# A change to a kernel

A Trainium2 kernel in raw Bass. Each change is traced through the code before it is run; then its result is given, and at the end why.

## The inputs

From the reference program:

~~~python
D_MODEL = 1024
BATCH = 1
SEQ = 256
DEPTH = 2
CHUNK = 64
N_MEM = 256
NORM_EPS = 1e-6
NEG_BIG = -1e30
GATE_CLIP = 60.0
MIX_WIDTH = D_MODEL
POOL_WIDTH = MIX_WIDTH // 2
POOL_WINDOWS = (2, 4, 8, 16)
POOL_GROUPS = len(POOL_WINDOWS)
POOL_GROUP_DIM = POOL_WIDTH // POOL_GROUPS
REC_WIDTH = MIX_WIDTH - POOL_WIDTH
REC_EXPAND = 128
REC_HEADS = REC_WIDTH // REC_EXPAND
REC_HEAD_DIM = REC_WIDTH // REC_HEADS
ATT_HEADS = 16
ATT_HEAD_DIM = MIX_WIDTH // ATT_HEADS
BAND_CHUNKS = 8
BAND = (BAND_CHUNKS + 1) * CHUNK
REL_CLIP = 256
MEM_HEADS = 4
MEM_HEAD_DIM = D_MODEL // MEM_HEADS
FF_DIM = 4 * D_MODEL
N_EVEN = (DEPTH + 1) // 2
N_ODD = DEPTH // 2
N_A_LAYERS = DEPTH // 2
N_B_LAYERS = DEPTH - N_A_LAYERS
HEAD_DIM = 64
SB_HEADS = D_MODEL // HEAD_DIM
SWA_Q_HEADS = D_MODEL // HEAD_DIM
SWA_KV_HEADS = 4
SWA_GROUP = SWA_Q_HEADS // SWA_KV_HEADS
WINDOW = 128
Q_BLOCK = 128
D_FF = 2816
ROPE_THETA = 10000.0
RMS_EPS = 1e-6
FFN_RES_SCALE = 0.5
def setup_inputs(seed=0):
    out = dict(first_inputs(seed))
    for name, value in second_inputs(seed + 1).items():
        if name != "x":
            out[name + "_2"] = value
    return out
def setup_inputs(seed=0):
    import zlib
    import numpy as np
    out = dict(_drawn_inputs(seed))
    spreads = {}
    factors = {'rec_out_gain': 2.774,
     'rel_bias': 4.163,
     'ffn1_norm_2': 8.0,
     'mix_norm_2': 8.0,
     'ffn2_norm_2': 8.0,
     'kv_norm_2': 8.0,
     'swa_sinks_2': 200.0,
     'final_norm_2': 23.749}
    for name, (base, spread) in spreads.items():
        noise = np.random.default_rng([zlib.crc32(name.encode()), seed]).standard_normal(out[name].shape)
        drawn = base * np.exp(spread * noise) if base else spread * noise
        out[name] = __import__('jax').numpy.asarray(drawn.astype(out[name].dtype))
    for name, factor in factors.items():
        out[name] = (out[name] * factor).astype(out[name].dtype)
    return out
~~~

## The kernel

This version passes the check below. Parts that the changes do not touch are left out, as marked.

~~~python
from contextlib import ExitStack
import numpy as np
import concourse.bass as bass
from concourse import mybir
P = 128
S = 256
TB = S // P
D = 1024
KT = D // P
CH = 256
RAW = 3
RING = 3
AHEAD = RING - 1
EPS = 1e-6
NEG = -1e30
LOWEST = -3e38
REL = 256
FF = 4096
DFF = 2816
LEVELS = (64, 32, 16, 8, 4, 2, 1)
POOL_WINDOWS = (2, 4, 8, 16)
GATE_CLIP = 60.0
N_NORMS = 24
WARM_START, WARM_POST, WARM_ADD, WARM_BLOCK = 20, 26, 10, 3
class Counts:
    def __init__(self, norm, rms, xn, turned, x, y, chunk, copied, hid, hid_hi, up, head, ctx, rot):
        self.norm, self.rms, self.xn, self.turned, self.x, self.y = norm, rms, xn, turned, x, y
        self.chunk, self.copied = chunk, copied
        self.hid, self.hid_hi, self.up, self.head, self.ctx, self.rot = hid, hid_hi, up, head, ctx, rot
def constants():
    i = np.arange(P)
    t = {}
    t["ident"] = np.eye(P)
    t["after"] = (i[:, None] > i[None, :])
    t["upto"] = (i[:, None] <= i[None, :])
    span, pair = [], []
    for m in LEVELS:
        half = (i // m) % 2
        mid = (i // (2 * m)) * 2 * m + m - 1
        tau, tok = i[:, None], i[None, :]
        right = (half[None, :] == 1) & (tau > mid[None, :]) & (tau <= tok)
        left = (half[None, :] == 0) & (tau > tok) & (tau <= mid[None, :])
        span.append(right | left)
        same = (i[:, None] // (2 * m)) == (i[None, :] // (2 * m))
        pair.append(same & (half[:, None] == 0) & (half[None, :] == 1))
    t["span"] = np.concatenate(span, 1)
    t["pair"] = np.concatenate(pair, 1)
    tok = np.arange(S)
    pool = []
    for w in POOL_WINDOWS:
        for b in range(TB):
            tau = b * P + i[:, None]
            inside = (tau <= tok[None, :]) & (tau > tok[None, :] - w)
            count = np.minimum(tok + 1, w).astype(np.float32)[None, :]
            pool.append(inside / count - (tau == tok[None, :]))
    t["pool"] = np.concatenate(pool, 1)
    q = tok.reshape(TB, P)
    band, swa = [], []
    for b in range(TB):
        qq = q[b][:, None]
        kk = tok[None, :]
        seen = slice(0, (b + 1) * P)
        band.append(np.where(kk // 64 <= qq // 64, 0.0, NEG)[:, seen])
        swa.append(np.where((qq - kk >= 0) & (qq - kk < 128), 0.0, NEG)[:, seen])
    t["band"] = np.concatenate(band, 1)
    t["swa"] = np.concatenate(swa, 1)
    t["strict"] = (i[:, None] < i[None, :])
    half = 32
    freq = np.float32(10000.0) ** (-np.arange(half, dtype=np.float32) / np.float32(half))
    ang = tok.astype(np.float32)[None, :] * freq[:, None].astype(np.float32)
    t["cos"] = np.tile(np.cos(ang), (4, 1))
    t["sin"] = np.tile(np.sin(ang), (4, 1))
    turn = np.zeros((P, P))
    for d in range(P):
        if d % 64 < half:
            turn[d + half, d] = -1.0
        else:
            turn[d - half, d] = 1.0
    t["turn"] = turn
    t["low"] = np.concatenate([np.eye(64), np.zeros((64, 64))], 0) @ np.concatenate([np.eye(64), np.eye(64)], 1)
    t["high"] = np.concatenate([np.zeros((64, 64)), np.eye(64)], 0) @ np.concatenate([np.eye(64), np.eye(64)], 1)
    t["flip"] = 8.0 * np.eye(P)[::-1]
    t["ones"] = np.ones((P, P))
    return {k: np.ascontiguousarray(v, dtype=np.float32) for k, v in t.items()}
def build(nc, a, out):
    f32 = mybir.dt.float32
    f32r = mybir.dt.float32r
    bf16 = mybir.dt.bfloat16
    i32 = mybir.dt.int32
    ACT = mybir.ActivationFunctionType
    ALU = mybir.AluOpType
    X = mybir.AxisListType.X
    ctx = ExitStack()
    def sb(name, shape, dt=f32):
        return ctx.enter_context(nc.sbuf_tensor(name, shape, dt))
    def sem(name):
        return ctx.enter_context(nc.semaphore(name))
    with ctx:
# ... lines 99 to 110 left out
        ident = sb("ident", [P, P])
        zeros = sb("zeros", [P, 512], bf16)
        stat = sb("stat", [P, 8, 2 * N_NORMS])
        eps = sb("eps", [P, 3])
        arena = sb("arena", [P, 15872])
        Y = ctx.enter_context(nc.psum_tensor("Y", [P, 4, 512], f32))
        C = ctx.enter_context(nc.psum_tensor("C", [P, 4, 512], f32))
        used = [0]
        def room(cols, start=None):
            at = used[0] if start is None else start
            used[0] = at + cols
            assert used[0] <= 15872
            return arena[:, at:at + cols]
        def tiles(ap, n):
            return ap.rearrange("p (a b) -> p a b", a=n)
# ... lines 126 to 129 left out
        both = [tiles(room(4 * S), 4) for _ in range(2)]
# ... lines 131 to 152 left out
        SEEN = 3 * P
# ... lines 154 to 216 left out
        probs_used = sem("probs_used")
        sink_ready = sem("sink_ready")
        ctx_hi, ctx_lo = sem("ctx_hi"), sem("ctx_lo")
# ... lines 220 to 230 left out
        def weight(name, l):
            return a[name] if l is None else a[name][l]
        def col(name, l, c, off=0):
            first = c * CH + off
            return weight(name, l).rearrange("(k p) n -> p k n", p=P)[:, :, bass.ds(first, CH)]
        def row(name, l, r, off=0):
            return weight(name, l)[bass.ds(r * CH + off, CH), :].rearrange("(k p) n -> p k n", p=P)
# ... lines 238 to 242 left out
        def mem_q(l):
            return [("w_mem_q", l, c, "T", "at") for c in range(4)]
        def mem_k(l):
            return [("w_mem_kv", l, c, "T", "mem") for c in range(4)]
        def mem_v(l):
            return [("w_mem_kv", l, 4 + c, "N", "mem") for c in range(4)]
        def halves(t, c):
            return t[:, 2 * c:2 * c + 2, :]
        def wide(t, c):
            return t[:, :, c * CH:(c + 1) * CH]
# ... lines 253 to 273 left out
        for l in range(2):
# ... lines 275 to 277 left out
            else:
                net += [("norm", "at", "double"), ("q_cols", q_cols, q_to), ("softmax", "swa", 16),
                        ("rows", "swa_w_o_2", 0)]
            net += [("add", 1.0), ("norm", "at"), ("swiglu", "ffn2", l), ("add", 0.5)]
# ... lines 282 to 284 left out
        N_REL, N_GLU = FF // CH, DFF // CH
# ... lines 286 to 313 left out
        before, so_far = [], dict(norm=0, rms=0, xn=0, turned=0, x=0, y=0, chunk=0, copied=0, hid=0,
                                  hid_hi=0, up=0, head=0, ctx=0, rot=0)
# ... lines 316 to 319 left out
        N_CHUNKS = so_far["chunk"]
        def glu_turns(n):
            return (N_GLU - 1) // 2 - (n + 3 * N_GLU == N_CHUNKS)
# ... lines 323 to 328 left out
        def behind_post(at):
            return Counts(at.norm + 1, at.rms + 1, at.xn, at.turned, at.x + 2, at.y, at.chunk, at.copied, at.hid,
                          at.hid_hi, at.up, at.head, at.ctx, at.rot)
        def rows_of(kind):
            return ((0, S), (S, 2 * S)) if kind == "mem" else ((0, P), (P, SEEN))
        def ctx_bank(kind, i):
            if kind == "mem":
                return Y[:, i, :] if i < 2 else C[:, i - 2, :]
            return Y[:, i % 2, 0:S] if i < 6 else C[:, i - 6, 0:S]
        block = ctx.enter_context(nc.Block())
        @block.sync
        def _(sp):
            def load(src, slot, at, first=False):
                if not first:
                    sp.wait_ge(lo_split, at - RAW + 1)
                sp.dma_start(raw[:, slot, :].rearrange("p (k n) -> p k n", k=src.shape[1]), src) \
                    .then_inc(loaded[slot], 16)
# ... lines 346 to 348 left out
            for s, at in before:
                n = at.chunk
                if s[0] in ("cols", "even_cols", "q_cols", "kv_cols", "meanwhile"):
                    for i, (name, l, c, _, _) in enumerate(s[1]):
                        load(col(name, l, c), (n + i) % RAW, n + i, n + i < RAW)
                        if s[0] == "even_cols" and i == RAW:
                            sp.dma_start(mem_x, a["mem"][0].rearrange("(b p) d -> p b d", p=P)).then_inc(mem_in, 16)
                elif s[0] == "rows":
# ... lines 357 to 384 left out
        def _(pool):
            for i, factor in enumerate((1, 4, -4)):
                nc.gpsimd.memset(eps[:, i:i + 1], factor * EPS)
            nc.gpsimd.memset(zeros[:], 0.0).then_inc(setup, 1)
            pool.dma_start(ident[:], a["ident"]).then_inc(ident_in, 16)
            for s, at in before:
                if s[0] in ("norm", "post", "even_cols", "meanwhile") and at.norm > 0:
                    for i in range(at.norm, at.norm + (2 if s[0] == "meanwhile" else 1)):
                        if i >= 2:
                            pool.wait_ge(*gain_done[i - 2])
                        pool.dma_start(gain[:, i % 2, :], gain_rows[i].partition_broadcast(P)).then_inc(gains_in[i % 2], 16)
                if s[0] == "even_cols":
# ... lines 397 to 401 left out
                    for to, src in ((og, a["rec_out_gain"][0].partition_broadcast(P)),
# ... lines 403 to 405 left out
                        pool.dma_start(to, src).then_inc(even_in, 16)
                elif s[0] == "cols" and s[1] is qkv_cols:
                    pool.wait_ge(x_ready, at.x)
                    pool.dma_start(mask, a["band"]).then_inc(band_in, 16)
                    pool.dma_start(flip_c, a["flip"]).then_inc(band_in, 16)
                elif s[0] == "cols" and s[1] is stick_cols:
                    pool.wait_ge(x_ready, at.x)
                    for to, src in ((mask[:, 0:P], a["strict"]), (after_s, a["after"]), (ones_s, a["ones"])):
                        pool.dma_start(to, src).then_inc(stick_in, 16)
                elif s[0] == "kv_cols":
                    pool.wait_ge(x_ready, at.x)
                    for to, src in ((rope[:, 0, :], a["cos"]), (rope[:, 1, :], a["sin"]), (turn_c, a["turn"]),
                                    (low_c, a["low"]), (high_c, a["high"]), (mask, a["swa"]),
                                    (sinks[:, 0:16], a["swa_sinks_2"][0].partition_broadcast(P))):
                        pool.dma_start(to, src).then_inc(swa_in, 16)
                elif s[0] == "softmax" and s[1] == "band":
                    table = a["rel_reversed"]
                    for p in range(8):
# ... lines 424 to 440 left out
        def _(act):
            seq = [0]
            def again(ins):
                seq[0] += 1
                ins.then_inc(act_seq, 1)
                act.wait_ge(act_seq, seq[0])
            def exp_and_ln():
                nc.scalar.preload_act_table_set("natural_log_exp_and_others")
            def hi(n, t=None):
                if n >= N_CHUNKS:
                    return
                step = (lambda k, v: v) if t is None else (lambda k, v: t * k + v)
                act.wait_ge(loaded[n % RAW], step(6 // RAW * 16, 16 * (n // RAW + 1)))
                if n >= RING:
                    act.wait_ge(chunk_done, step(6, n - RING + 1))
                nc.scalar.activation(w_hi[:, n % RING, :], raw[:, n % RAW, :], ACT.Copy).then_inc(hi_split, 1)
            def guess(src, b, at):
                j = 2 * at.rms + b
                nc.scalar.activation(xn[:, b, :], src, ACT.Square, accum_out=stat[:, 0, j:j + 1]).then_inc(squared, 1)
                act.wait_ge(squared, j + 1)
                ln = nc.scalar.activation(stat[:, 1, j:j + 1], stat[:, 0, j:j + 1], ACT.Ln, bias=eps[:, 1:2], scale=4.0 / D)
                nc.scalar.activation(stat[:, 3, j:j + 1], stat[:, 0, j:j + 1], ACT.Identity, bias=eps[:, 2:3], scale=-4.0 / D)
                again(ln)
                nc.scalar.activation(stat[:, 2, j:j + 1], stat[:, 1, j:j + 1], ACT.Exp, scale=-0.5).then_inc(guessed, 1)
            def norm_guess(to, at, behind_rows=False):
                for b in range(TB):
                    if behind_rows and b == 1:
                        hi(at.chunk - 1 + AHEAD)
                    if to == "mem":
                        act.wait_ge(mem_in, 16)
                    elif at.x == 0:
                        act.wait_ge(tokens_in[b], 16)
                    else:
                        act.wait_ge(x_ready, at.x - 1 + b)
                    guess(mem_x[:, b, :] if to == "mem" else x[:, b, :], b, at)
            def norm_hi(to, at, banks):
                for b in range(TB):
                    for h in range(2):
                        act.wait_ge(xt_ready, at.turned + 2 * b + h + 1)
                        nc.scalar.activation((mem_h if to == "mem" else at_h)[:, 4 * h:4 * h + 4, b * P:(b + 1) * P],
                                             tiles(banks[:, 2 * b + h, :], 4), ACT.Copy).then_inc(at_hi, 1)
# ... lines 482 to 496 left out
            def post(at, behind_rows):
                for b in range(TB):
                    if b == 0:
                        act.wait_ge(y_ready, at.y)
                    else:
                        if behind_rows:
                            hi(at.chunk - 1 + AHEAD)
                        act.wait_ge(chunk_done, at.chunk)
                    guess(Y[:, 2 * b:2 * b + 2, :], b, at)
            def copied(i, specs, to, at):
                act.wait_ge(chunk_done, at.chunk + i + 1)
                f = ACT.Silu if specs is even_cols and i < 2 else ACT.Copy
                size = 64 ** -0.5 if specs is stick_cols and specs[i][2] < 4 else 1.0
                nc.scalar.activation(to[i], tiles(C[:, i % 4, :], 2), f, scale=size).then_inc(cols_copied, 1)
            def meanwhile(specs, to, at, behind_rows):
                then = behind_post(at)
                post(at, behind_rows)
                for i in range(len(specs)):
                    hi(at.chunk + i + AHEAD)
                    if i == len(specs) - 1:
                        norm_hi("at", then, Y)
                    copied(i, specs, to, at)
                    if i == 0:
                        norm_guess("at", then)
            def cols(specs, to, at):
                for i in range(len(specs)):
                    hi(at.chunk + i + AHEAD)
                    copied(i, specs, to, at)
            def rows(at, first):
                for i in range(first, 3):
                    hi(at.chunk + i + AHEAD)
            def relu_ff(at):
                n = at.chunk
                def units(j, t=None):
                    step = (lambda v: v) if t is None else (lambda v: t * 3 + v)
                    up = n if j == 0 else n + 2 * j - 1
                    act.wait_ge(chunk_done, up + 1 if t is None else t * 6 + (up + 1))
                    nc.scalar.activation(relu[j % 3], C[:, j % 3, :], ACT.Relu).then_inc(cols_copied, 1)
                    act.wait_ge(cols_copied, step(at.copied + j + 1))
                    nc.scalar.activation(full[j % 3], relu[j % 3], ACT.Square)
                    nc.scalar.activation(hid_h[:, j % 3, :], relu[j % 3], ACT.Square).then_inc(hid_hi, 1)
# ... lines 538 to 547 left out
                def gate(j, t=None):
                    step = (lambda k, v: v) if t is None else (lambda k, v: t * k + v)
                    act.wait_ge(chunk_done, step(6, (n if j == 0 else n + 3 * j - 1) + 1))
                    nc.scalar.activation(relu[j % 2], C[:, 2 * (j % 2), :], ACT.Silu).then_inc(cols_copied, 1)
# ... lines 552 to 554 left out
                def three(j, t=None):
                    b = n + 2 + 3 * j + AHEAD
                    hi(b, t)
                    gate(j + 1, t)
                    hi(b + 1, t)
                    hi(b + 2, t)
# ... lines 561 to 567 left out
            def contexts(i, at, kind):
                if kind == "stick":
                    act.wait_ge(weights_used, 2 * i + 2)
                else:
                    act.wait_ge(probs_used, at.head + (i + 1 if kind == "mem" else 2 * i + 2))
                if kind == "mem":
                    nc.scalar.activation(at_h[:, 2 * i:2 * i + 2, :], tiles(ctx_bank(kind, i), 2), ACT.Copy).then_inc(ctx_hi, 1)
                else:
                    nc.scalar.activation(at_h[:, i, :], ctx_bank(kind, i), ACT.Copy).then_inc(ctx_hi, 1)
            def softmax(kind, heads, at):
                h0 = at.head
                for i in range(heads + 4):
                    if i < heads:
# ... lines 581 to 583 left out
                        for b, (first, end) in enumerate(rows_of(kind)):
                            j = 2 * i + b
                            src, size = (C[:, i % 2, :], 0.0625) if kind == "mem" else (sc[i % 2], 1.0)
                            last = nc.scalar.activation(pr[i % 3][:, first:end], src[:, first:end], ACT.Exp,
                                                        bias=a_stat[:, 0, j:j + 1], scale=size, accum_out=a_stat[:, 1, j:j + 1])
                        if kind == "swa":
                            last = nc.scalar.activation(a_stat[:, 3, 2 * i:2 * i + 2], a_stat[:, 0, 2 * i:2 * i + 2], ACT.Exp,
                                                        bias=sinks[:, i:i + 1])
                        last.then_inc(probs_ready, 1)
                    if 2 <= i < heads + 2:
# ... lines 594 to 598 left out
                        nc.scalar.activation(pT[k % 2][:, 0:width], C[:, 2 + k % 2, 0:width], ACT.Copy).then_inc(probs_copied, 1)
                    if i >= 3 and (kind == "mem" or i % 2 == 0) and i - 3 < heads:
                        contexts(i - 3 if kind == "mem" else (i - 3) // 2, at, kind)
            def stick(at):
                for i in range(16 + 5):
# ... lines 604 to 611 left out
                    if 3 <= i < 16 + 3:
                        w = pT[(i - 3) % 3][:, 0:SEEN]
                        act.wait_ge(suffix_added, i - 2)
                        nc.scalar.activation(w, w, ACT.Exp).then_inc(weights_ready, 1)
                    if i >= 5 and i % 2 == 1:
                        contexts((i - 5) // 2, at, "stick")
            def even_cols_(specs, to, at):
# ... lines 619 to 701 left out
        def _(dve):
            V = nc.vector
            seq = [0]
            def again(ins):
                seq[0] += 1
                ins.then_inc(dve_seq, 1)
                dve.wait_ge(dve_seq, seq[0])
            def lo(n, t=None):
                if n >= N_CHUNKS:
                    return
                dve.wait_ge(hi_split, n + 1 if t is None else t * 6 + (n + 1))
                V.tensor_tensor(w_lo[:, n % RING, :], raw[:, n % RAW, :], w_hi[:, n % RING, :].bitcast(f32),
                                ALU.subtract).then_inc(lo_split, 1)
            def newton(guess, mean, scratch):
                again(V.tensor_tensor(scratch[0], guess, guess, ALU.mult))
                again(V.tensor_tensor(scratch[0], scratch[0], mean, ALU.mult))
                again(V.tensor_scalar(scratch[1], scratch[0], -0.5, 1.5, ALU.mult, ALU.add))
                again(V.tensor_tensor(scratch[2], guess, scratch[1], ALU.mult))
            def rms(b, at):
                j = 2 * at.rms + b
                guess, v4, part, r = (stat[:, k, j:j + 1] for k in (2, 3, 4, 6))
                dve.wait_ge(guessed, j + 1)
                again(V.scalar_tensor_tensor(part, guess, v4, guess, ALU.mult, ALU.mult))
                again(V.scalar_tensor_tensor(r, part, 3.0, guess, ALU.add, ALU.mult))
            def scaled(src, b, at, same=False):
                j = 2 * at.rms + b
                if same:
                    j -= 2
                else:
                    rms(b, at)
                if at.norm == 0:
                    dve.wait_ge(first_gain_in, 16)
                else:
                    dve.wait_ge(gains_in[at.norm % 2], 16 * ((at.norm + 1) // 2))
                return V.scalar_tensor_tensor(xn[:, b, :], src, stat[:, 6, j:j + 1], gain[:, at.norm % 2, :], ALU.mult, ALU.mult)
            def norm_scale(to, at):
                for b in range(TB):
                    src = mem_x[:, b, :] if to == "mem" else x[:, b, :]
                    scaled(src, b, at, to == "same").then_inc(xn_ready, 1)
            def norm_lo(to, at, banks):
                h, l = (mem_h, mem_l) if to == "mem" else (at_h, at_l)
                for b in range(TB):
                    for k in range(2):
                        dve.wait_ge(at_hi, at.turned + 2 * b + k + 1)
                        part = (slice(None), slice(4 * k, 4 * k + 4), slice(b * P, (b + 1) * P))
                        V.tensor_tensor(l[part], tiles(banks[:, 2 * b + k, :], 4), h[part].bitcast(f32),
                                        ALU.subtract).then_inc(at_lo, 1)
# ... lines 749 to 762 left out
            def post(at, behind_lo=False):
                for b in range(TB):
                    if behind_lo and b == 1:
                        lo(at.chunk - 1 + AHEAD)
                    again(scaled(Y[:, 2 * b:2 * b + 2, :].rearrange(flat), b, at))
                    V.tensor_tensor(x[:, b, :], x[:, b, :], xn[:, b, :], ALU.add).then_inc(x_ready, 1)
            def meanwhile(n, at):
                then = behind_post(at)
                post(at, True)
                for i in range(n):
                    lo(at.chunk + i + AHEAD)
                    if i == 0:
                        norm_scale("at", then)
                    if i == n - 1:
                        norm_lo("at", then, Y)
            def add(factor, at):
                for b in range(TB):
                    if b == 0:
                        dve.wait_ge(y_ready, at.y)
                    else:
                        dve.wait_ge(chunk_done, at.chunk)
                    V.scalar_tensor_tensor(x[:, b, :], Y[:, 2 * b:2 * b + 2, :].rearrange(flat), factor, x[:, b, :],
                                           ALU.mult, ALU.add).then_inc(x_ready, 1)
            def cols(first, n, at):
                for i in range(first, n):
                    lo(at.chunk + i + AHEAD)
            def relu_ff(at):
                n = at.chunk
                def units(j, t=None):
                    dve.wait_ge(hid_hi, at.hid_hi + j + 1 if t is None else t * 3 + (at.hid_hi + j + 1))
                    V.tensor_tensor(hid_l[:, j % 3, :], full[j % 3], hid_h[:, j % 3, :].bitcast(f32),
                                    ALU.subtract).then_inc(hid_lo, 1)
# ... lines 795 to 803 left out
                def units(j, t=None):
                    step = (lambda k, v: v) if t is None else (lambda k, v: t * k + v)
                    dve.wait_ge(chunk_done, step(6, (n if j == 0 else n + 3 * j - 1) + 2))
                    dve.wait_ge(cols_copied, step(2, at.copied + j + 1))
                    up = C[:, 2 * (j % 2) + 1, :]
                    V.tensor_tensor(full[j % 2], up, relu[j % 2], ALU.mult)
                    V.tensor_tensor(hid_h[:, j % 2, :], up, relu[j % 2], ALU.mult).then_inc(up_used, 1)
                    dve.wait_ge(up_used, step(2, at.up + j + 1))
                    V.tensor_tensor(hid_l[:, j % 2, :], full[j % 2], hid_h[:, j % 2, :].bitcast(f32),
                                    ALU.subtract).then_inc(hid_lo, 1)
# ... lines 814 to 816 left out
                def three(j, t=None):
                    b = n + 2 + 3 * j + AHEAD
                    lo(b, t)
                    lo(b + 1, t)
                    units(j + 1, t)
                    lo(b + 2, t)
# ... lines 823 to 828 left out
            def contexts(i, at, kind):
                dve.wait_ge(ctx_hi, at.ctx + i + 1)
                if kind == "mem":
                    V.tensor_tensor(at_l[:, 2 * i:2 * i + 2, :], tiles(ctx_bank(kind, i), 2),
                                    at_h[:, 2 * i:2 * i + 2, :].bitcast(f32), ALU.subtract).then_inc(ctx_lo, 1)
                else:
                    V.tensor_tensor(at_l[:, i, :], ctx_bank(kind, i), at_h[:, i, :].bitcast(f32),
                                    ALU.subtract).then_inc(ctx_lo, 1)
            def softmax(kind, heads, at):
                h0 = at.head
                rows = rows_of(kind)
                for i in range(heads + 5):
                    if i < heads:
# ... lines 842 to 853 left out
                        dve.wait_ge(scores_scaled, h0 + i + 1)
                        if kind == "swa":
                            V.tensor_scalar(a_stat[:, 0, two], a_stat[:, 4, two], -1.0, sinks[:, 16 + i:17 + i], ALU.mult,
                                            ALU.min).then_inc(scores_max, 1)
# ... lines 858 to 860 left out
                    if 1 <= i <= heads:
                        k = i - 1
                        two = slice(2 * k, 2 * k + 2)
                        dve.wait_ge(probs_ready, h0 + k + 1)
                        if kind == "swa":
                            again(V.tensor_tensor(a_stat[:, 1, two], a_stat[:, 1, two], a_stat[:, 3, two], ALU.add))
                        again(V.reciprocal(a_stat[:, 2, two], a_stat[:, 1, two]))
# ... lines 868 to 870 left out
                        last.then_inc(probs_scaled, 1)
                    if i >= 4 and (kind == "mem" or i % 2 == 1) and i - 4 < heads:
                        contexts(i - 4 if kind == "mem" else (i - 4) // 2, at, kind)
            def rope_(t, c, done):
                cos, sin = (rope[:, i:i + 1, :].broadcast_to([P, 2, S]) for i in range(2))
                dve.wait_ge(turned, done + c + 1)
                if c >= 1:
                    dve.wait_ge(rotated, done + c)
                V.tensor_tensor(tiles(rot[0], 2), halves(t, c), cos, ALU.mult)
                again(V.tensor_tensor(tiles(rot[1], 2), tiles(Y[:, c, :], 2), sin, ALU.mult))
                V.tensor_tensor(halves(t, c), tiles(rot[0], 2), tiles(rot[1], 2), ALU.add).then_inc(rotated, 1)
            def rope_keys(at):
                dve.wait_ge(swa_in, 16 * 7)
                V.tensor_scalar(sinks[:, 16:32], sinks[:, 0:16], -1.0, None, ALU.mult).then_inc(sink_ready, 1)
                rope_(kT, 0, at.rot - 1)
            def q_cols_(n, at):
                for i in range(n):
                    lo(at.chunk + i + AHEAD)
                    if i >= 1:
                        rope_(qT, i - 1, at.rot)
                rope_(qT, n - 1, at.rot)
                dve.wait_ge(sink_ready, 1)
            def stick(at):
                for i in range(16 + 6):
# ... lines 895 to 904 left out
                    if 2 <= i < 16 + 2:
# ... lines 906 to 909 left out
                        V.tensor_tensor(pT[h % 3][:, 0:SEEN], C[:, 2 + h % 2, 0:SEEN], bias[h % 2][:, 0:SEEN],
                                        ALU.add).then_inc(suffix_added, 1)
                    if i >= 6 and i % 2 == 0:
                        contexts((i - 6) // 2, at, "stick")
            def even_cols_(n, at):
# ... lines 915 to 1028 left out
        def _(pe):
            mm = nc.tensor.matmul
            def split_ready(n, t=None):
                pe.wait_ge(lo_split, n + 1 if t is None else t * 6 + (n + 1))
            def col_chunk(n, kind, h, l, bank, t=None, split=None):
# ... lines 1034 to 1037 left out
                for i in range(2):
# ... lines 1039 to 1044 left out
                        passes = [((h[:, k, part], wh[:, k, :]), (h[:, k, part], wl[:, k, :]), (l[:, k, part], wh[:, k, :]))
                                  for k in range(KT)]
                    order = [(k, j) for k in range(KT) for j in range(3)]
                    if split is not None:
                        order = [(k, j) for j in ((0, 2, 1) if kind == "T" else (0, 1, 2)) for k in range(KT)]
                    for step, (k, j) in enumerate(order):
                        if split is not None and step % 4 == 0 and (kind == "N" or i == 0) and step // KT != 1:
                            pe.wait_ge(at_hi if step < KT else at_lo, split + (2 * i if kind == "N" else 2) + k // 4 + 1)
                        last = mm(to, *passes[k][j], start=step == 0, stop=step == 3 * KT - 1)
                last.then_inc(chunk_done, 1)
            def row_chunk(n, h, l, first, end, t=None, blocks=range(TB)):
                split_ready(n, t)
                wh, wl = (w[:, n % RING, :].rearrange("p (k c) -> p k c", k=2) for w in (w_hi, w_lo))
                for b in blocks:
                    for k in range(2):
                        part = slice(b * P, (b + 1) * P)
                        for still, moving, j in ((h[k], wh, 0), (h[k], wl, 1), (l[k], wh, 2)):
                            for half in range(2):
                                last = mm(Y[:, 2 * b + half, :], still[:, part], moving[:, k, half * 512:(half + 1) * 512],
                                          start=first and k == 0 and j == 0, stop=end and k == 1 and j == 2)
                    if b == 1:
                        last.then_inc(chunk_done, 1)
                    elif end:
                        last.then_inc(y_ready, 1)
            def cols(specs, at, some=None):
                for i in range(len(specs)) if some is None else some:
                    kind, src = specs[i][3:]
                    if i >= 4:
                        pe.wait_ge(cols_copied, at.copied + i - 3)
                    h, l = (mem_h, mem_l) if src == "mem" else (at_h, at_l)
                    col_chunk(at.chunk + i, kind, h, l, i % 4, split=at.turned - 4 if src == "at" and i == 0 else None)
            def meanwhile(specs, at):
                n = len(specs)
                pe.wait_ge(cols_copied, at.copied)
                cols(specs, at, range(n - 1))
                norm(behind_post(at), Y)
                cols(specs, at, range(n - 1, n))
            def rows(at, some, of=None):
                def chunk(r, blocks=range(TB)):
                    row_chunk(at.chunk + r, [at_h[:, 2 * r + k, :] for k in range(2)], [at_l[:, 2 * r + k, :] for k in range(2)],
                              r == 0, r == 3, blocks=blocks)
                for r in some:
                    if of is not None:
                        pe.wait_ge(ctx_lo, at.ctx + (r - 3 if of == "mem" else 2 * r - 6))
                    if r < 2:
                        chunk(r)
                if 3 in some:
                    for b in range(TB):
                        for r in (2, 3):
                            chunk(r, [b])
            def norm(at, banks, doubled=False, warm=False):
                for b in range(TB):
                    if doubled and b == 1:
                        pe.wait_ge(kdup_copied, 1)
                    elif warm and b == 1:
                        stay_warm(WARM_BLOCK)
                    pe.wait_ge(xn_ready, at.xn + b + 1)
                    for h in range(2):
                        for k in range(4):
                            last = nc.tensor.transpose(banks[:, 2 * b + h, k * P:(k + 1) * P],
                                                       xn[:, b, (4 * h + k) * P:(4 * h + k + 1) * P], ident[:])
                        last.then_inc(xt_ready, 1)
            def stay_warm(n):
                for _ in range(n):
                    mm(C[:, 3, :], zeros[:, 0:P], zeros[:], start=True, stop=True)
            def clear_y(at):
                pe.wait_ge(x_ready, at.x)
                if at.rot > 0:
                    pe.wait_ge(rotated, at.rot)
                for i in range(4):
                    mm(Y[:, i, :], zeros[:, 0:P], zeros[:], start=True, stop=False)
            def hidden(slot):
                return [[t[:, slot, k * S:(k + 1) * S] for k in range(2)] for t in (hid_h, hid_l)]
            def relu_ff(at):
                n = at.chunk
                def up(j, t=None):
                    col_chunk(n + 2 * j - 1, "T", at_h, at_l, j % 3, t)
                def down(j, t=None, end=False):
                    pe.wait_ge(hid_lo, at.hid + j + 1 if t is None else t * 3 + (at.hid + j + 1))
                    row_chunk(n + 2 * N_REL - 1 if end else n + 2 * j + 2, *hidden(j % 3), False, end, t)
                col_chunk(n, "T", at_h, at_l, 0, split=at.turned - 4)
                with nc.tensor.Fori(0, (N_REL - 1) // 3) as t:
                    for j in range(3):
                        up(j + 1, t)
                        down(j, t)
                down(N_REL - 1, end=True)
            def swiglu(at, same):
                n = at.chunk
                def gate_up(j, t=None):
                    col_chunk(n + 3 * j - 1, "T", at_h, at_l, 2 * (j % 2), t)
                    col_chunk(n + 3 * j, "T", at_h, at_l, 2 * (j % 2) + 1, t)
                def down(j, t=None, end=False):
                    pe.wait_ge(hid_lo, at.hid + j + 1 if t is None else t * 2 + (at.hid + j + 1))
                    row_chunk(n + 3 * N_GLU - 1 if end else n + 3 * j + 4, *hidden(j % 2), False, end, t)
                col_chunk(n, "T", at_h, at_l, 0, split=at.turned - 4)
                if same:
                    clear_y(at)
                col_chunk(n + 1, "T", at_h, at_l, 1)
                with nc.tensor.Fori(0, (N_GLU - 1) // 2) as t:
                    for j in range(2):
                        gate_up(j + 1, t)
                        down(j, t)
                down(N_GLU - 1, end=True)
            def half_of(t, h):
                return t[64 * (h % 2):64 * (h % 2) + 64, h // 2, :]
            def context(i, values, weights, used):
                to = ctx_bank("pair", i // 2)[64 * (i % 2):64 * (i % 2) + 64, :]
                mm(to, values(0), weights[:, 0:S], start=True, stop=False)
                mm(to[:, P:S], values(1), weights[:, S:SEEN], start=False, stop=True).then_inc(used, 1)
            def softmax(kind, heads, at):
                h0 = at.head
                pe.wait_ge(cols_copied, at.copied)
                if kind == "band":
                    pe.wait_ge(band_in, 32)
                for i in range(heads + 3):
                    if i < heads:
                        if i >= 2:
                            pe.wait_ge(probs_ready if kind == "mem" else scores_scaled, h0 + i - 1)
                        if kind == "swa" and i % 4 == 0:
                            pe.wait_ge(rotated, at.rot - 3 + i // 4)
                        if kind == "band" and i % 2 == 0:
                            pe.wait_ge(bias_in[i // 2 % 2], 16 * (i // 4 + 1))
                        for b, (first, end) in enumerate(rows_of(kind)):
                            q, keys = slice(b * P, (b + 1) * P), slice(0, end - first)
                            to = C[:, i % 2, first:end]
                            if kind == "mem":
                                for k in range(2):
                                    last = mm(to, qT[:, 2 * i + k, q], mem_kT[:, 2 * i + k, :], start=k == 0, stop=k == 1)
                            elif kind == "band":
                                mm(to, half_of(qT, i)[:, q], half_of(kT, i)[:, keys], start=True, stop=False)
                                some = bias[i // 2 % 2][:, i % 2 * S + (1 - b) * P:i % 2 * S + S]
                                last = mm(to, flip_c, some, start=False, stop=True)
                            else:
                                part = slice(64 * (i % 2), 64 * (i % 2) + 64)
                                last = mm(to, half_of(qT, i)[:, q], kdup[part, i // 4, keys], start=True, stop=True)
                        last.then_inc(scores_ready, 1)
                    if 2 <= i < heads + 2:
                        k = i - 2
                        pe.wait_ge(probs_scaled, h0 + k + 1)
                        if k >= 2:
                            pe.wait_ge(probs_copied, h0 + k - 1)
                        turn = ((0, 0), (1, 2), (2, 1), (3, 3)) if kind == "mem" else ((0, 0), (1, 1), (2, 2))
                        for to, src in turn:
                            last = nc.tensor.transpose(C[:, 2 + k % 2, to * P:(to + 1) * P], pr[k % 3][:, src * P:(src + 1) * P], ident[:])
                        last.then_inc(probs_turned, 1)
                    if i >= 3:
                        k = i - 3
                        pe.wait_ge(probs_copied, h0 + k + 1)
                        if kind == "mem":
                            for half in range(2):
                                for kb in range(2):
                                    first = k * S + half * P
                                    last = mm(ctx_bank(kind, k)[:, half * S:(half + 1) * S], vt[:, kb, first:first + P],
                                              pT[k % 2][:, kb * S:(kb + 1) * S], start=kb == 0, stop=kb == 1)
                            last.then_inc(probs_used, 1)
                        else:
                            if k >= 12 and k % 2 == 0:
                                pe.wait_ge(scores_scaled, h0 + 9 + k // 2)
                            elif k >= 4 and k % 2 == 0:
                                pe.wait_ge(ctx_lo, at.ctx + k // 2 - 1)
                            head = k if kind == "band" else k // 4
                            context(k, lambda kb: vt[:, kb, head * 64:head * 64 + 64], pT[k % 2], probs_used)
                pe.wait_ge(ctx_lo, at.ctx + (2 if kind == "mem" else 6))
            def rope_(t, c, at):
                mm(Y[:, c, :], turn_c, halves(t, c), start=True, stop=True).then_inc(turned, 1)
            def rope_keys(at):
                pe.wait_ge(cols_copied, at.copied + 2)
                pe.wait_ge(swa_in, 16 * 7)
                rope_(kT, 0, at)
            def q_cols_(specs, at):
                n = len(specs)
                for i in range(n + 1):
                    if i < n:
                        cols(specs, at, [i])
                    if i >= 1:
                        pe.wait_ge(cols_copied, at.copied + i)
                        rope_(qT, i - 1, at)
            def double(at):
                pe.wait_ge(rotated, at.rot)
                for h in range(4):
                    last = mm(C[:, 2 + h // 2, h % 2 * S:(h % 2 + 1) * S], low_c if h % 2 == 0 else high_c, kT[:, h // 2, :],
                              start=True, stop=True)
                last.then_inc(kdup_ready, 1)
            def stick(at):
                pe.wait_ge(cols_copied, at.copied)
                pe.wait_ge(stick_in, 48)
                for i in range(16 + 4):
                    if i < 16:
                        if i >= 2:
                            pe.wait_ge(keep_ready, i - 1)
                        mm(C[:, i % 2, 0:S], half_of(kT, i)[:, 0:P], half_of(qT, i), start=True, stop=True)
                        mm(C[:, i % 2, S:SEEN], half_of(kT, i)[:, P:S], half_of(qT, i)[:, P:S], start=True,
                           stop=True).then_inc(z_ready, 1)
                    if 2 <= i < 16 + 2:
                        h = i - 2
                        keep, bank = pr[h % 2], 2 + h % 2
                        pe.wait_ge(keep_masked, h + 1)
                        if h >= 2:
                            pe.wait_ge(suffix_added, h - 1)
                        mm(C[:, bank, 0:S], after_s, keep[:, 0:S], start=True, stop=False)
                        mm(C[:, bank, P:S], ones_s, keep[:, S:SEEN], start=False, stop=True)
                        mm(C[:, bank, S:SEEN], after_s, keep[:, S:SEEN], start=True, stop=True).then_inc(suffix_ready, 1)
                    if i >= 4:
                        h = i - 4
                        pe.wait_ge(weights_masked, h + 1)
                        if h >= 12 and h % 2 == 0:
                            pe.wait_ge(keep_ready, 9 + h // 2)
                        elif h >= 4 and h % 2 == 0:
                            pe.wait_ge(ctx_lo, at.ctx + h // 2 - 1)
                        context(h, lambda kb: vt[:, kb, h * 64:h * 64 + 64], pT[h % 3], weights_used)
                pe.wait_ge(ctx_lo, at.ctx + 6)
            def even_cols_(specs, at):
                for i in range(len(specs)):
                    cols(specs, at, [i])
                    if i == 3:
                        norm(at, Y)
                    elif i == 6:
                        pe.wait_ge(at_lo, at.turned + 4)
                        pe.wait_ge(pool_in, 32)
                        pe.wait_ge(cols_copied, at.copied + 6)
                        for g in range(4):
                            for b in range(TB):
                                table = pool_c[g // 2][:, (g % 2 * 2 + b) * S:(g % 2 * 2 + b + 1) * S]
                                last = mm(Y[:, 2 + g // 2, g % 2 * S:(g % 2 + 1) * S], u_t[:, b, g * P:(g + 1) * P], table,
                                          start=b == 0, stop=b == 1)
                        last.then_inc(pool_ready, 1)
                    elif i == 8:
                        pe.wait_ge(keys_ready, 1)
# ... lines 1273 to 1278 left out
                        for g in range(4):
                            last = mm(Y[:, 2 + g // 2, g % 2 * S:(g % 2 + 1) * S], pool_w[:, g, :], pooled[:, g, :],
                                      start=True, stop=True)
                        last.then_inc(mix_ready, 1)
            def even(at):
                pe.wait_ge(decays_ready, 1)
                pe.wait_ge(keys_copied, 1)
                for l in range(2 + len(LEVELS)):
                    if l < 1 + len(LEVELS):
# ... lines 1288 to 1291 left out
                        for h in range(4):
                            for b in range(TB):
                                table = (after_c, upto_c)[b] if l == 0 else span_c[:, (l - 1) * P:l * P]
                                to = h % 2 * S + b * P
                                last = mm(Y[:, 2 * (l % 2) + h // 2, to:to + P], f_t[:, b, h * P:(h + 1) * P], table,
                                          start=True, stop=True)
                        last.then_inc(level_sum, 1)
                    if l == 0:
                        pe.wait_ge(cols_copied, at.copied)
                        for b in range(TB):
                            part = slice(b * P, (b + 1) * P)
                            for h in range(4):
                                last = mm(C[:, b, h * P:(h + 1) * P], k_d[:, h, part], q_d[:, h, part], start=True, stop=True)
                        last.then_inc(level_score, 1)
                    if l >= 1:
# ... lines 1307 to 1310 left out
                        for b in range(1 if l == 1 else TB):
                            for h in range(4):
                                keys = qk[:, h, 0:P] if l == 1 else qk[:, h, b * P:(b + 1) * P]
                                queries = qk[:, h, P:S] if l == 1 else keys
                                last = mm(C[:, bank + b, h * P:(h + 1) * P], keys, queries, start=True, stop=True)
                        last.then_inc(level_score, 1)
                pe.wait_ge(level_used, 2 + len(LEVELS))
                pe.wait_ge(level_exp, 1 + len(LEVELS))
                for b in range(TB):
                    for h in range(4):
                        head = slice(h * P, (h + 1) * P)
                        if b == 1:
                            mm(C[:, 2 + b, head], score[2][:, h, :], v_t[:, 0, head], start=True, stop=False)
                        last = mm(C[:, 2 + b, head], score[b][:, h, :], v_t[:, b, head], start=b == 0, stop=True)
                last.then_inc(rec_ready, 1)
                rows(at, range(2))
# ... lines 1327 to 1334 left out
            for (s, at), last, after in zip(before, [None] + net, net[1:] + [None]):
                if s[0] == "norm" and s[1] != "out":
                    if last is None:
                        stay_warm(WARM_START)
                    elif last[0] == "post":
                        stay_warm(WARM_POST)
                    elif last[0] == "add":
                        stay_warm(WARM_ADD)
                    if after[0] in ("relu_ff", "swiglu") and s[1] != "same":
                        clear_y(at)
                    if s[1] == "same":
# ... lines 1346 to 1375 left out
def kernel(**inputs):
# ... lines 1377 to 1384 left out
    for name, v in data.items():
        arrays["in_" + name] = v
        args[name] = nc.dram_tensor("in_" + name, v.shape, mybir.dt.from_np(v.dtype), kind="ExternalInput").ap()
    out = nc.dram_tensor("out_0", (1, S, D), mybir.dt.float32, kind="ExternalOutput").ap()
# ... lines 1389 to 1392 left out
~~~

## The check

Each version is built for the chip and then run in the instruction-level simulator with its race detector on. The run must end, and the outputs must be finite and agree with the reference within bounds. A version can fail by a data race, a semaphore race, a deadlock, NaN or inf, wrong values, a read of memory that it has not written, or a refusal by the build. The simulator fills memory that was never written with NaN and refuses most reads of bytes that still belong to an earlier tile.

## Change 1, to the kernel above

~~~diff
--- before.py
+++ after.py
@@ -22,6 +22,7 @@
 GATE_CLIP = 60.0
 N_NORMS = 24
 WARM_START, WARM_POST, WARM_ADD, WARM_BLOCK = 20, 26, 10, 3
+WARM_SCORES, WARM_CONTEXT = 2, 2
 class Counts:
     def __init__(self, norm, rms, xn, turned, x, y, chunk, copied, hid, hid_hi, up, head, ctx, rot):
         self.norm, self.rms, self.xn, self.turned, self.x, self.y = norm, rms, xn, turned, x, y
@@ -1107,6 +1108,9 @@
             def stay_warm(n):
                 for _ in range(n):
                     mm(C[:, 3, :], zeros[:, 0:P], zeros[:], start=True, stop=True)
+            def stay_warm_aside(n):
+                for _ in range(n):
+                    mm(Y[:, 3, :], zeros[:, 0:P], zeros[:], start=True, stop=True)
             def clear_y(at):
                 pe.wait_ge(x_ready, at.x)
                 if at.rot > 0:
@@ -1178,6 +1182,8 @@
                                 part = slice(64 * (i % 2), 64 * (i % 2) + 64)
                                 last = mm(to, half_of(qT, i)[:, q], kdup[part, i // 4, keys], start=True, stop=True)
                         last.then_inc(scores_ready, 1)
+                        if kind == "swa" and i >= 2:
+                            stay_warm_aside(WARM_SCORES)
                     if 2 <= i < heads + 2:
                         k = i - 2
                         pe.wait_ge(probs_scaled, h0 + k + 1)
@@ -1204,6 +1210,8 @@
                                 pe.wait_ge(ctx_lo, at.ctx + k // 2 - 1)
                             head = k if kind == "band" else k // 4
                             context(k, lambda kb: vt[:, kb, head * 64:head * 64 + 64], pT[k % 2], probs_used)
+                            if kind == "swa":
+                                stay_warm_aside(WARM_CONTEXT)
                 pe.wait_ge(ctx_lo, at.ctx + (2 if kind == "mem" else 6))
             def rope_(t, c, at):
                 mm(Y[:, c, :], turn_c, halves(t, c), start=True, stop=True).then_inc(turned, 1)
~~~

### Trace

1. Hunk 1 adds `WARM_SCORES, WARM_CONTEXT = 2, 2`. Hunk 2 adds `stay_warm_aside`, matmuls of `zeros[:, 0:P]` by `zeros[:]` into `Y[:, 3, :]` with `start=True`, no wait, no increment. Hunk 3 calls it after `scores_ready` for "swa" heads `i >= 2`. Hunk 4 calls it after each "swa" `context(k, ...)`. Touched: PSUM bank 3 of `Y`, SBUF `zeros`.

2. Operands. The output is 128 x 512 fp32, exactly one 2 KiB bank. `zeros` is bf16 [128, 512], so both operands are bf16 in SBUF and the moving size is 512. The only writer is `nc.gpsimd.memset(zeros[:], 0.0).then_inc(setup, 1)`. The TensorE wait on `setup` is left out; `stay_warm(WARM_START)` reads the same bytes as the first TensorE work, so whatever orders that read precedes the new ones in the same stream. No space is added.

3. Who uses `Y[:, 3, :]` just before the "swa" softmax? The net runs `("q_cols", q_cols, q_to), ("softmax", "swa", 16)`. The softmax waits `rotated >= at.rot - 3 + i // 4` for i = 0, 4, 8, 12, giving `at.rot - 3` to `at.rot`: four increments, so four q chunks, c = 0..3. TensorE `rope_` writes `mm(Y[:, c, :], turn_c, halves(t, c), ...)`, so chunk 3 lands in `Y[:, 3, :]`. VectorE reads it in `again(V.tensor_tensor(tiles(rot[1], 2), tiles(Y[:, c, :], 2), sin, ALU.mult))` and afterwards does `.then_inc(rotated, 1)`, the increment that reaches `at.rot`.

4. Is that read finished when the first dummy matmul issues? Hunk 3 first fires at i = 2. The softmax's direct waits on `rotated` passed by then are only that of i = 0, `rotated >= at.rot - 3`, which covers chunk 0. The wait that names chunk 3 comes at i = 12. So direct waits leave i = 2..11 uncovered, and an indirect chain is needed.

5. The chain. At i = 2 TensorE first runs `pe.wait_ge(probs_ready if kind == "mem" else scores_scaled, h0 + i - 1)`, that is `scores_scaled >= h0 + 1`. The incrementing line is left out (lines 842 to 853 of VectorE `softmax`, lines 581 to 583 on ScalarE). What is printed: VectorE waits `scores_scaled >= h0 + i + 1` directly after its omitted block, before the read of `a_stat[:, 4, two]`, the form of a same-engine read-after-write wait; ScalarE's Exp reads `sc[i % 2]` and its omitted part is three lines. Both place the scaling of head 0 in VectorE's `softmax`. VectorE's `q_cols_` ends with `rope_(qT, n - 1, at.rot)` before `softmax` begins, and inside it `again` executes `dve.wait_ge(dve_seq, seq[0])` on completion of the very instruction that reads `Y[:, 3, :]`. Every later VectorE instruction therefore starts after that read completed, and its increment carries the order to TensorE. The guard `i >= 2` coincides with the guard of this wait.

6. A printed chain for the rest. Later in i = 2, `pe.wait_ge(probs_scaled, h0 + k + 1)` with k = 0 is met by VectorE's `last.then_inc(probs_scaled, 1)` in `softmax`, also after the `again`. This covers all dummies from i = 3 on and all of hunk 4, whose first call is at i = 3. Only the two matmuls at i = 2 depend on step 5.

7. Does the softmax itself use bank 3 of `Y`? `ctx_bank` for pairs 0..5 gives `Y[:, i % 2, 0:S]`, banks 0 and 1; pairs 6 and 7 give `C[:, 0]` and `C[:, 1]`. Scores use `C[:, i % 2]`, transposes `C[:, 2 + k % 2]`. No ScalarE or VectorE access meets `Y[:, 3]`. The Trainium skill, "PSUM — Partial Sum Buffer", states that a first matmul clears written-bits only in its own bank, so the groups in `context` are untouched; the dummies also come after each group's `stop=True`.

8. Row tiles. Score matmuls use 64-partition operands, the dummies 128. The same page warns about different row tiles writing one bank; these go to `C` and `Y[:, 3]`, different banks.

9. After the softmax. The last dummies follow `context(15, ...)` at i = 18. Next, `rows` calls `row_chunk`, which writes `Y[:, 2 * b + half, :]`; bank 3 (b = 1, half = 1) begins with `start=first and k == 0 and j == 0` at r = 0. The PSUM page says matmuls start and complete in program order, so this write follows the dummies and overwrites the zeros. VectorE's `add` reads bank 3 only after `chunk_done >= at.chunk`, posted by a later matmul.

10. Semaphore counts. `scores_ready` and `probs_used` stay attached to the same matmuls; nothing is added or removed, so no wait changes value and no cycle can form.

11. Weighing. The riskiest access is the i = 2 write to `Y[:, 3, :]` against VectorE's rope read of chunk 3. It is closed by `pe.wait_ge(... scores_scaled, h0 + i - 1)` behind the `again` in `rope_`, with the increment itself unprinted. Values and counts are unchanged. The version is expected to pass, a data race on that bank being the residual risk.

Verdict before the run: it passes the check (chance of passing: 88 in 100).

### Result

The version passed the check. It also gave the right result on a Trainium2 chip.

## Why change 1 passed

A near version failed with a data race:

~~~text
PsumBankConflict: PSUM bank conflict (core 0): Activation READ(Y) and the earlier PE WRITE(Y) both use PSUM bank 0, partitions 0-31, and nothing orders them: the earlier instruction is PE instruction #10792 and engine Activation is only synchronized with PE instructions through #10777.
Prior Instruction I-11254 :  PE Matmult out=[dt.float32@Y_set+256:[[2048, 128], [1, 256]]] in=[dt.bfloat16@zeros_set:[[512, 128], [1, 256]], dt.bfloat16@zeros_set:[[512, 128], [1, 128]]] start_tensor_calc=True stop_tensor_calc=True tile_size=(128, 128) tile_position=(0, 0) 
[cut]
~~~

From that version to this one:

~~~diff
--- before.py
+++ after.py
@@ -23,5 +23,5 @@
 N_NORMS = 24
 WARM_START, WARM_POST, WARM_ADD, WARM_BLOCK = 20, 26, 10, 3
-WARM_SCORES, WARM_CONTEXT = 3, 3
+WARM_SCORES, WARM_CONTEXT = 2, 2
 class Counts:
     def __init__(self, norm, rms, xn, turned, x, y, chunk, copied, hid, hid_hi, up, head, ctx, rot):
@@ -1111,5 +1111,5 @@
             def stay_warm_aside(n):
                 for _ in range(n):
-                    mm(Y[:, 0, S:2 * S], zeros[:, 0:P], zeros[:, 0:S], start=True, stop=True)
+                    mm(Y[:, 3, :], zeros[:, 0:P], zeros[:], start=True, stop=True)
             def clear_y(at):
                 pe.wait_ge(x_ready, at.x)
@@ -1183,5 +1183,5 @@
                                 last = mm(to, half_of(qT, i)[:, q], kdup[part, i // 4, keys], start=True, stop=True)
                         last.then_inc(scores_ready, 1)
-                        if kind == "swa":
+                        if kind == "swa" and i >= 2:
                             stay_warm_aside(WARM_SCORES)
                     if 2 <= i < heads + 2:
~~~

The change holds because the dummy matmuls land in a bank that no other engine touches in the "swa" softmax once VectorE's `rope_` has finished with it. `ctx_bank` gives `Y[:, i % 2, 0:S]` for pairs 0 to 5 and `C[:, i - 6, 0:S]` for pairs 6 and 7, so the contexts leave banks 2 and 3 of `Y` alone.

The near version wrote `Y[:, 0, S:2 * S]`, columns disjoint from the contexts but in bank 0. Its message names an Activation read of `Y` against PE Matmult I-11254 on `zeros`, bank 0, partitions 0-31. The reader is likely the copy in `contexts` of pair 0: it waits on `probs_used`, which the last matmul of `context(1, ...)` posts, and `stay_warm_aside(WARM_CONTEXT)` follows that increment unseen by ScalarE. The rule is in the Trainium skill, "PSUM — Partial Sum Buffer": two engines collide on one bank × quadrant even at disjoint columns. The message agrees.

Bank 3 has one printed reader in the phase before, VectorE's `rope_` for chunk 3. The guard `i >= 2` puts the first dummy behind the wait on `scores_scaled`, `h0 + i - 1`, while of the softmax's waits on `rotated` heads 0 and 1 have passed only `rotated >= at.rot - 3`, which covers chunk 0. Bank 3 without that guard: not run.

The trace in hindsight. Step 7 decided the case by listing the banks that `ctx_bank`, the scores and the transposes use, and the near version's message shows that exact risk. Step 5 rested on left-out lines: it inferred that VectorE posts `scores_scaled` after the `again` in `rope_`; the clean race-detector run settles that the two matmuls at i = 2 are ordered after the rope read. Step 2 rested on the unprinted TensorE wait for `setup`, and step 3 inferred four q chunks from the waits `at.rot - 3` to `at.rot`; the run agrees with both.

To carry over. When filler matmuls are added after a `then_inc`, list every ScalarE and VectorE access to the target PSUM bank in that phase and the one before, by bank and not by columns, and find the TensorE wait that follows the bank's last reader.
